# A change to a kernel

A Trainium2 kernel in raw Bass. Each change is traced through the code before it is run; then its result is given, and at the end why.

## The inputs

From the reference program:

~~~python
D_MODEL = 1024
BATCH = 1
SEQ = 256
DEPTH = 2
DEC_BATCH = 1
DEC_SEQ = 64
PAST_LEN = 512
CHUNK = 64
Q_BLOCK = 128
N_MIXERS = 2
N_DIFF_LAYERS = (DEPTH + 1) // 2
N_FOX_LAYERS = DEPTH // 2
DIFF_HEADS = 8
DIFF_HD = D_MODEL // (2 * DIFF_HEADS)
FOX_HEADS = 16
FOX_HD = D_MODEL // FOX_HEADS
N_GROUPS = 4
EXPERTS_PER_GROUP = 4
N_EXPERTS = N_GROUPS * EXPERTS_PER_GROUP
TOP_K_IN_GROUP = 2
D_EXPERT = 512
EPS = 1e-6
NEG_INF = -1e30
kernel_name = 'hybrid_diff_fox_hmoe_stream_step'
~~~

The reference program's inputs, by name, type and shape:

~~~text
x_prompt: float32 [1, 256, 1024]
x_sample: float32 [1, 64, 1024]
cache_diff_k: float32 [1, 1, 512, 8, 128]
cache_diff_v: float32 [1, 1, 512, 8, 128]
cache_fox_k: float32 [1, 1, 512, 16, 64]
cache_fox_v: float32 [1, 1, 512, 16, 64]
cache_fox_logf: float32 [1, 1, 512, 16]
norm_mix: float32 [2, 1024]
norm_ffn: float32 [2, 1024]
diff_w_in: float32 [1, 1024, 3072]
diff_w_out: float32 [1, 1024, 1024]
diff_q_norm: float32 [1, 64]
diff_k_norm: float32 [1, 64]
diff_lambda_q1: float32 [1, 64]
diff_lambda_k1: float32 [1, 64]
diff_lambda_q2: float32 [1, 64]
diff_lambda_k2: float32 [1, 64]
diff_subln: float32 [1, 128]
fox_w_in: float32 [1, 1024, 4112]
fox_b_f: float32 [1, 16]
fox_w_out: float32 [1, 1024, 1024]
fox_q_norm: float32 [1, 64]
fox_k_norm: float32 [1, 64]
moe_w_group: float32 [2, 1024, 4]
moe_b_group: float32 [2, 4]
moe_w_expert: float32 [2, 1024, 16]
moe_b_expert: float32 [2, 16]
moe_w_gate: float32 [2, 16, 1024, 512]
moe_w_up: float32 [2, 16, 1024, 512]
moe_w_down: float32 [2, 16, 512, 1024]
~~~

## The kernel

This version passes the check below. Parts that the changes do not touch are left out, as marked.

~~~python
from contextlib import ExitStack
import math
import numpy as np
import concourse.bass as bass
from concourse import mybir
F32 = mybir.dt.float32
F32R = mybir.dt.float32r
I32 = mybir.dt.int32
ALU = mybir.AluOpType
ACT = mybir.ActivationFunctionType
AX = mybir.AxisListType.X
P = 128
D = 1024
SEQ, DEC, PAST = 256, 64, 512
TILES = 3
TOK = TILES * P
KB = D // P
HD = 64
PAIRS = D // P
FOX_HEADS = 16
GROUPS, PER_GROUP, EXPERTS = 4, 4, 16
F = 512
# ... lines 23 to 27 left out
ROWS = [128, 128, 64]
# ... lines 29 to 33 left out
IN_BLOCKS = [6, 8]
OUT_BLOCKS = D // F
BASE_IN, BASE_OUT, BASE_MOE = [0, 0], [0, 0], [0, 0]
_n = 0
for _l in range(2):
    BASE_IN[_l] = _n
    BASE_OUT[_l] = BASE_IN[_l] + 2 * IN_BLOCKS[_l]
# ... lines 41 to 46 left out
DT_BANK = [4, 7]
BACK = [5, 6, 3, 4, 2, 5]
LAST = [m for m in ORDER if m[1] < PER_GROUP]
C_ID, C_IOTA, C_TRI, C_BEFORE, C_AFTER, C_ONE = (i * P for i in range(6))
C_VALID = 6 * P
C_PRIO = C_VALID + TILES
C_WIDTH = C_PRIO + 4 + 1
# ... lines 54 to 70 left out
    for t, (keys, at, q0) in enumerate(zip(KEYS, BCOL, (0, P, PAST))):
# ... lines 72 to 76 left out
class Unit:
    def __init__(self, base, i, g=0):
        n = base + i
        self.slot, self.hslot, self.static = n % RAW, n % HI, n
        self.n = g * PER_LOOP + n
        self.arrivals = g * (16 * PER_LOOP // RAW) + 16 * (n // RAW + 1)
def build(nc, A):
    with ExitStack() as ctx:
        S = lambda name: ctx.enter_context(nc.semaphore(name))
        start = (nc.sbuf_base + 63) // 32 * 32
        at = [start]
        def sb(name, shape, dt=F32, offset=None):
            size = (int(np.prod(shape[1:])) * 4 + 31) // 32 * 32
            if offset is None:
                offset = at[0]
                at[0] += size
            return nc.alloc_sbuf_tensor_at(name, shape, dt, offset=offset)
# ... lines 94 to 98 left out
        cst = sb("cst", [P, C_WIDTH])
        ident = cst[:, C_ID:C_ID + P]
        iota = cst[:, C_IOTA:C_IOTA + P]
        tri = cst[:, C_TRI:C_TRI + P]
        before = cst[:, C_BEFORE:C_BEFORE + P]
        after = cst[:, C_AFTER:C_AFTER + P]
# ... lines 105 to 120 left out
        at[0] = own_at
# ... lines 122 to 128 left out
        at[0] = max(at[0], own_end)
# ... lines 130 to 140 left out
        hT_hi = sb("hT_hi", [P, KB, TOK], F32R, offset=region)
        hT_lo = sb("hT_lo", [P, KB, TOK], F32R, offset=region + 12288)
# ... lines 143 to 148 left out
        at[0] = region + 24576
# ... lines 150 to 168 left out
        at[0] = region
        xT_hi = sb("xT_hi", [P, KB, P], F32R)
        xT_lo = sb("xT_lo", [P, KB, P], F32R)
        pick = sb("pick", [P, TILES, P], F32R)
# ... lines 173 to 175 left out
        hidT_hi = sb("hidT_hi", [P, 4, P], F32R)
        hidT_lo = sb("hidT_lo", [P, 4, P], F32R)
# ... lines 178 to 183 left out
        assert at[0] <= h_at
        at[0] = h_at
        h2 = sb("h2", [P, TILES, D])
# ... lines 187 to 192 stand in the diff
        over_hT = sb("over_hT", [P, F])
        top = max(top, at[0])
# ... lines 195 to 209 left out
        ps = ctx.enter_context(nc.psum_tensor("ps", [P, 8, 512], F32))
        raw_ready = [S(f"raw_ready{i}") for i in range(RAW)]
        hi_ready, lo_ready, units_used = S("hi_ready"), S("lo_ready"), S("units_used")
# ... lines 213 to 225 left out
        per_layer = dict(
            sq0=3, rstd0=3, h_ready0=3, tr0=6, hi0=6, lo0=6, proj_done=12, low_moved=6, low_added=6, qk_sq=12, qk_ms=12, qk_r=4, qk_n1=12,
            qk_normed=12, qk_tr=12, qk_evac=12, v_copied=6, g_done=0, k_stored=16 * 2 * TILES, v_stored=16 * TILES,
            k_loaded0=64, k_loaded1=64, v_loaded0=64, v_loaded1=64,
            q_zeroed=1, bias_ready=8, alibi=16, past_tr=8, past_ev=8, scores_done=24, max_done=24, neg_done=24, exp_done=24,
# ... lines 231 to 237 stand in the diff
        OV = [{name: S(f"{name}{l}") for name in ("flag_ready", "over_load", "over_used", "over_act", "over_hid", "over_tr",
# ... lines 239 to 295 left out
        def _(sp):
# ... lines 297 to 308 left out
            for l in range(2):
# ... lines 310 to 323 left out
                sp.wait_ge(OV[l]["flag_ready"], 1)
                flag_v = sp.value_load(flag[0:1, 0:1])
                with sp.If(flag_v > 0):
                    with sp.Fori(0, EXPERTS) as e:
                        for t in range(TILES):
                            for j, (kind, half) in enumerate([("g", 0), ("g", 1), ("u", 0), ("u", 1), ("d", 0), ("d", 1)]):
                                sp.wait_ge(OV[l]["over_used"], e * 18 + 6 * t + j + 1)
# ... lines 331 to 338 stand in the diff
        def _(pool):
# ... lines 340 to 370 left out
            for l in range(2):
# ... lines 372 to 393 left out
                if l == 0:
                    for dst, src in head_vectors:
                        pool.dma_start(dst, src).then_inc(lam_loaded, 16)
                    pool.dma_start(dist[:, :], A["c_dist"]).then_inc(L["alibi"], 16)
# ... lines 398 to 403 stand in the diff
                    pool.tensor_tensor(rr[b % 2], ms[b % 2], neghalf[:, :], ALU.pow).then_inc(L["qk_r"], 1)
                    if b >= 2:
                        for t in range(TILES):
                            pool.wait_ge(L["qk_normed"], B["qk_normed"] + 3 * b + t + 1)
                            out = token_rows(K_OUT[l][0], K_OUT[l][1], t)[:, (b - 2) * F:(b - 1) * F]
# ... lines 409 to 454 left out
        def _(act):
            A_ = nc.scalar.activation
            def split_hi(U):
                act.wait_ge(raw_ready[U.slot], U.arrivals)
                if U.static >= HI:
                    act.wait_ge(units_used, U.n - HI + 1)
                A_(w_hi[:, U.hslot, :], w_raw[:, U.slot, :], ACT.Copy).then_inc(hi_ready, 1)
            def split_slab(base, k, g=0):
                for half in range(2):
                    split_hi(Unit(base, 2 * k + half, g))
            for l in range(2):
                B = BEFORE[l]
                for t in range(TILES):
# ... lines 468 to 470 left out
                            act.wait_ge(x_padded, 1)
# ... lines 472 to 480 stand in the diff
                    A_(dst, src, ACT.Copy).then_inc(L["hi0"], 1)
                split_slab(BASE_IN[l], 1)
                if l == 1:
                    act.wait_ge(fox["wf_loaded"], 16)
                    A_(w_f_hi[:, :, :], w_f[:, :, :], ACT.Copy).then_inc(fox["wf_hi"], 1)
                def evacuate_qk(b):
                    for t in range(TILES):
                        i = 3 * b + t
                        act.wait_ge(L["qk_tr"], B["qk_tr"] + i + 1)
                        bank = ps[:, 6 + i % 2, :].rearrange("p (k n) -> p k n", k=4)
# ... lines 491 to 500 left out
                for b in range(IN_BLOCKS[l]):
                    kind = in_kind(b)
                    split_hi(Unit(BASE_IN[l], 2 * b + 4))
                    for t in range(TILES):
                        wait_sum(act, B, "proj_done", BASE_IN[l], b, t)
                        n, src = ROWS[t], acc(b, t)
                        if t == 2:
# ... lines 508 to 521 left out
                            src = low_rows[:, b % 2, :]
                        if kind in "qk":
                            if b >= 2:
                                act.wait_ge(L["qk_tr"], B["qk_tr"] + 3 * (b - 2) + t + 1)
                            A_(qk[0:n, b % 2, t, :], src[0:n, :], ACT.Square).then_inc(L["qk_sq"], 1)
                        elif kind == "v":
                            A_(v_new[0:n, t, (b - 4) * F:(b - 3) * F], src[0:n, :], ACT.Copy).then_inc(L["v_copied"], 1)
                        else:
                            if b == 6 and t == 0:
# ... lines 531 to 537 stand in the diff
                    if l == 0 and b == 4:
                        act.wait_ge(lam_dots, 2)
                        A_(lamw[:, 2:4], lamw[:, 0:2], ACT.Exp).then_inc(lam_exps, 1)
                def alibi(p):
                    if p >= 2:
                        act.wait_ge(L["max_done"], B["max_done"] + 3 * (p - 2) + 3)
                    A_(bias[:, p % 2, :], dist[:, :], ACT.Copy, scale=2.0 ** -(p + 1)).then_inc(L["bias_ready"], 1)
# ... lines 545 to 549 left out
                def past_keys(p):
                    act.wait_ge(L["past_tr"], B["past_tr"] + p + 1)
                    A_(kT_past[:, p % 2, :], ps[:, 5, :], ACT.Copy).then_inc(L["past_ev"], 1)
                def exps(j, t):
                    act.wait_ge(L["neg_done"], B["neg_done"] + j + 1)
                    n = KEYS[t]
                    for c in range(2 if t < 2 else 1):
                        s = probs[:, j % 3, c * n:(c + 1) * n]
                        ins = A_(s, s, ACT.Exp, bias=nmx[:, j % 3, c:c + 1], scale=SCALE, accum_out=sm[:, j % 3, c:c + 1])
                    ins.then_inc(L["exp_done"], 1)
                def copy_dT(j, p, t):
# ... lines 561 to 563 left out
                    bank, q = ps[:, DT_BANK[j % 2], :], (DEC if l == 0 else P)
                    if t < 2:
                        n = KEYS[t] * (1 if l == 0 else 2)
                        A_(dT[:, j % 2, 0:n], bank[:, 0:n], ACT.Copy).then_inc(L["dT_copied"], 1)
                    else:
# ... lines 569 to 580 stand in the diff
                    if t == 1 and p + 1 < PAIRS:
                        past_keys(p + 1)
# ... lines 583 to 593 left out
                for i in range(2 * TILES):
                    t, half = divmod(i, 2)
                    act.wait_ge(L["o_tr"], B["o_tr"] + i + 1)
                    dst, src = hi_part(oT_hi, i)
# ... lines 598 to 615 left out
                for t in range(TILES):
                    for half in range(2):
                        i = 2 * t + half
                        act.wait_ge(L["tr1"], B["tr1"] + i + 1)
                        A_(h2T[:, 4 * half:4 * half + 4, t * P:(t + 1) * P], ps[:, i, :].rearrange("p (k n) -> p k n", k=4), ACT.Copy).then_inc(L["ev1"], 1)
                for t in range(TILES):
                    A_(h2_hi[:, t, :], h2[:, t, :], ACT.Copy).then_inc(L["h2hi"], 1)
                split_hi(Unit(BASE_OUT[l], 7))
                act.wait_ge(L["logit_sb"], B["logit_sb"] + 1)
                A_(ge, gd, ACT.Exp).then_inc(L["gexp"], 1)
                def silu(order, e, g):
                    wait_matrix(act, l, order, ("g", e), g)
# ... lines 628 to 639 stand in the diff
                    for m, (kind, e) in enumerate(order):
                        ahead = not (last and m >= len(order) - 2 and l == 1)
                        late = last and m >= len(order) - 2
                        if ahead and not late:
                            split_hi(Unit(BASE_MOE[l], 2 * (m + 4), g))
                        if kind == "g":
# ... lines 646 to 655 stand in the diff
                                A_(y_hi[:, i * F:(i + 1) * F], ps[:, 3 + i, :], ACT.Copy).then_inc(L["y_hi"], 1)
                        if ahead and not (last and m == len(order) - 1):
# ... lines 658 to 663 stand in the diff
                silu(FIRST, 0, 0)
                split_slab(BASE_MOE[l], 2)
                split_slab(BASE_MOE[l], 3)
                with act.Fori(0, GROUPS - 1) as g:
# ... lines 668 to 671 left out
                with act.If(flag_v > 0):
                    with act.Fori(0, EXPERTS) as e:
                        for t in range(TILES):
                            act.wait_ge(OV[l]["over_used"], e * 18 + 6 * t + 3)
                            A_(act_g[:, :], ps[:, 0, :], ACT.Silu).then_inc(OV[l]["over_act"], 1)
                            act.wait_ge(OV[l]["over_tr"], e * TILES + t + 1)
                            A_(over_hT[:, :], ps[:, 2, :], ACT.Copy).then_inc(OV[l]["over_ht"], 1)
                            act.wait_ge(OV[l]["over_x"], e * TILES + t + 1)
        @block.tensor
        def _(pe):
            mm, tr = nc.tensor.matmul, nc.tensor.transpose
            def split_mm(out, a_hi, a_lo, b_hi, b_lo, start, stop):
# ... lines 684 to 689 stand in the diff
                return hi, lo
            def transposes(B, src, ready, done, counts=(1, 2, 3), tiles=range(TILES)):
# ... lines 692 to 698 left out
            def project(B, base, b, a_hi, a_lo, low, done, free, last_transposes):
                for half in range(2):
                    U = Unit(base, 2 * b + half)
                    pe.wait_ge(lo_ready, U.n + 1)
                    hi, lo = unit_parts(U, F)
                    for t in range(TILES):
# ... lines 705 to 710 left out
                        for k in range(4):
                            kb = 4 * half + k
# ... lines 713 to 716 left out
                            else:
                                mm(acc(b, t), a_hi[:, kb, ts], hi[:, k, :], start=(kb == 0), stop=False)
                                ins = mm(acc(b, t), a_hi[:, kb, ts], lo[:, k, :], start=False, stop=(kb == KB - 1))
                        if half == 1 and t < TILES - 1:
                            ins.then_inc(L[done], 1)
                    ins.then_inc(units_used, 1)
            pe.wait_ge(const_loaded, 16)
# ... lines 724 to 729 stand in the diff
                    pe.wait_ge(fox["wf_lo"], 1)
                    for t in range(TILES):
                        for kb in range(KB):
# ... lines 733 to 783 left out
                its = list(items())
# ... lines 785 to 791 stand in the diff
                            pe.wait_ge(L["dT_copied"], B["dT_copied"] + 3 * (p - 2) + 3)
                    for i in range(PTILES):
                        ins = tr(ps[:, 5, i * P:(i + 1) * P], k_past[:, p % 2, i, :], ident)
                    ins.then_inc(L["past_tr"], 1)
# ... lines 796 to 802 left out
                def scores(j, p, t):
# ... lines 804 to 807 left out
                    if t < 2:
                        n = KEYS[t]
                        for c in range(2):
                            out = ps[:, s + c, 0:n]
                            cs = slice(c * HD, (c + 1) * HD)
# ... lines 813 to 824 left out
                def probs_T(j, p, t):
# ... lines 826 to 831 left out
                    pr, bank = probs[:, j % 3, :], ps[:, DT_BANK[j % 2], :]
# ... lines 833 to 845 left out
                def values(j, p, t):
# ... lines 847 to 854 left out
                    for m, (c0, w) in enumerate(members):
# ... lines 856 to 861 left out
                        else:
                            q = DEC if l == 0 else P
                            for kb in range(PTILES):
                                mm(out, d[:, kb * q + m * DEC:kb * q + m * DEC + DEC], v_past[:, p % 2, kb, c0:c0 + w], start=(kb == 0), stop=False)
                            ins = mm(out, d[0:DEC, PTILES * q + m * DEC:PTILES * q + m * DEC + DEC],
# ... lines 867 to 881 stand in the diff
                    if j + 2 < len(its):
# ... lines 883 to 909 left out
                for t in range(TILES):
                    for s in range(t):
                        mm(ps[:, 7, 4 * t:4 * t + 4], ones, ohv[:, s, :], start=(s == 0), stop=False)
                    ins = mm(ps[:, 7, 4 * t:4 * t + 4], before, ohv[:, t, :], start=(t == 0), stop=True)
                    if t == TILES - 1:
                        ins.then_inc(L["ranks"], 1)
                pe.wait_ge(L["h2lo"], B["h2lo"] + TILES)
# ... lines 917 to 929 stand in the diff
                    for t in range(TILES):
                        ins = tr(ps[:, 7, t * P:(t + 1) * P], pick[:, t, :].bitcast(F32), ident)
                    ins.then_inc(L["slot_done"], 1)
                def into(m, bank, g):
                    for half in range(2):
                        U = Unit(BASE_MOE[l], 2 * m + half, g)
                        pe.wait_ge(lo_ready, U.n + 1)
                        hi, lo = unit_parts(U, F)
                        for k in range(4):
                            kb = 4 * half + k
# ... lines 940 to 946 stand in the diff
                        pe.wait_ge(lo_ready, U.n + 1)
                        hi, lo = unit_parts(U, D)
                        for k in range(2):
# ... lines 950 to 958 stand in the diff
                        pe.wait_ge(L["pickT_taken"], B["pickT_taken"] + g + 1)
                    for k in range(4):
# ... lines 961 to 969 stand in the diff
                        mm(ps[:, BACK[i], :], pickT[:, t, :], y_hi[:, cs], start=True, stop=False)
                        mm(ps[:, BACK[i], :], pickT[:, t, :], y_lo[:, cs], start=False, stop=True).then_inc(L["back_done"], 1)
                def moe_round(order, g):
                    last = order is LAST
                    for m, (kind, e) in enumerate(order):
                        if kind == "g":
                            pe.wait_ge(L["silu_done"], B["silu_done"] + g * 4 + e)
                            if e == PER_GROUP:
                                pe.wait_ge(L["x_lo"], B["x_lo"] + g * 2 + 4)
                            into(2 + m, 0, g)
# ... lines 980 to 998 stand in the diff
                slots(0)
                into(1, 1, 0)
                with pe.Fori(0, GROUPS - 1) as g:
# ... lines 1002 to 1005 left out
                with pe.If(flag_v > 0):
                    pe.sem_inc(OV[l]["over_used"], 1)
                    with pe.Fori(0, EXPERTS) as e:
                        for t in range(TILES):
# ... lines 1010 to 1012 left out
                            for j in range(4):
                                pe.wait_ge(OV[l]["over_load"], e * 288 + 16 * (6 * t + j + 1))
                                bank, half = divmod(j, 2)
                                for k in range(4):
                                    kb = 4 * half + k
# ... lines 1018 to 1024 left out
                            for j in range(2):
                                pe.wait_ge(OV[l]["over_load"], e * 288 + 16 * (6 * t + 4 + j + 1))
                                for k in range(2):
                                    fb = 2 * j + k
# ... lines 1029 to 1034 left out
        def _(dve):
            v = nc.vector
            def split_lo(U):
                dve.wait_ge(hi_ready, U.n + 1)
                v.tensor_tensor(w_lo[:, U.slot, :], w_raw[:, U.slot, :], w_hi[:, U.hslot, :].bitcast(F32), ALU.subtract).then_inc(lo_ready, 1)
            def split_slab(base, k, g=0):
                for half in range(2):
                    split_lo(Unit(base, 2 * k + half, g))
            def norm(B, rstd_name, which, l, dst, done, tiles=range(TILES)):
                for t in tiles:
                    dve.wait_ge(L[rstd_name], B[rstd_name] + t + 1)
                    v.scalar_tensor_tensor(dst[:, t, :], x[:, t, :], rstd[:, t:t + 1], gain[:, which, :], ALU.mult, ALU.mult).then_inc(L[done], 1)
            v.memset(x[DEC:P, 2, :], 0.0).then_inc(x_padded, 1)
            for l in range(2):
# ... lines 1049 to 1057 stand in the diff
                    v.tensor_tensor(lo_part(hT_hi, hT_lo, i), src, hi.bitcast(F32), ALU.subtract).then_inc(L["lo0"], 1)
                split_slab(BASE_IN[l], 1)
                if l == 1:
                    v.tensor_copy(pick_heads[:, :, :].rearrange("h p (c n) -> h (p c) n", c=2),
                                  ident[0:FOX_HEADS, 0:FOX_HEADS].unsqueeze(2).to_broadcast([FOX_HEADS, FOX_HEADS, DEC])).then_inc(fox["heads_ready"], 1)
                    dve.wait_ge(fox["wf_hi"], 1)
                    v.tensor_tensor(w_f_lo[:, :, :], w_f[:, :, :], w_f_hi[:, :, :].bitcast(F32), ALU.subtract).then_inc(fox["wf_lo"], 1)
# ... lines 1065 to 1084 left out
                def offsets_lo():
# ... lines 1086 to 1089 left out
                    v.scalar_tensor_tensor(off_lo[:, 320:832], ps[0:FOX_HEADS, 6, 0:512], 1.0 / SCALE, off_hi[:, 320:832].bitcast(F32),
                                           ALU.mult, ALU.subtract).then_inc(fox["off_lo"], 1)
                def add_low(b):
                    dve.wait_ge(L["low_moved"], B["low_moved"] + b + 1)
                    low = low_rows[:, b % 2, :]
                    v.tensor_tensor(low, low, acc(b, 2)[0:DEC, :], ALU.add).then_inc(L["low_added"], 1)
                for b in range(IN_BLOCKS[l]):
                    kind = in_kind(b)
# ... lines 1098 to 1104 stand in the diff
                    if kind in "qk":
                        for t in range(TILES):
# ... lines 1107 to 1115 left out
                        for t in range(TILES):
                            n = ROWS[t]
                            src = acc(b, t) if t < 2 else low_rows[:, b % 2, :]
# ... lines 1119 to 1128 left out
                    if l == 0 and b == 4:
# ... lines 1130 to 1137 left out
                        link(dve, "dve", v.tensor_copy(lamw[0:HD, 6:7], ones[0:HD, 0:1]))
                        link(dve, "dve", v.tensor_copy(lamw[HD:P, 6:7], lamw[HD:P, 5:6]))
# ... lines 1140 to 1146 stand in the diff
                        dve.wait_ge(L["bias_ready"], B["bias_ready"] + p + 1)
                    else:
# ... lines 1149 to 1155 left out
                    for c in range(members):
                        src = flat[:, 0:n] if t == 2 else ps[:, s + c, 0:n]
# ... lines 1158 to 1183 left out
                def take_o(j, p, t):
                    dve.wait_ge(L["pv_done"], B["pv_done"] + j + 1)
                    n = ROWS[t]
                    cs = slice(p * P, (p + 1) * P)
# ... lines 1188 to 1202 left out
                if l == 1:
                    dve.wait_ge(L["g_done"], B["g_done"] + 6)
                row_max(*its[0])
# ... lines 1206 to 1211 stand in the diff
                    if j + 2 < len(its):
                        row_max(*its[j + 2])
# ... lines 1214 to 1220 left out
                for i in range(2 * TILES):
                    t, half = divmod(i, 2)
                    dve.wait_ge(L["o_hi"], B["o_hi"] + i + 1)
                    hi, src = hi_part(oT_hi, i)
# ... lines 1225 to 1243 left out
                if l == 0:
                    dve.wait_ge(small_loaded, 16 * SMALL)
# ... lines 1246 to 1254 stand in the diff
                def first_of(dst, vals, top_):
                    K(v.tensor_tensor(t4, vals, b4(top_), ALU.is_equal))
# ... lines 1257 to 1262 left out
                K(v.tensor_reduce(gmx, gl, AX, ALU.max))
# ... lines 1264 to 1270 stand in the diff
                K(v.tensor_scalar(pos, t4b, -1.0, None, ALU.add))
                def build_pick(g):
                    K_ = v.tensor_copy(pos_g[:, :], pos[:, :, bass.ds(g, 1)].rearrange("p t g -> p (t g)"))
                    K_.then_inc(L["pos_copied"], 1)
                    dve.wait_ge(L["pos_copied"], B["pos_copied"] + g + 1)
                    for t in range(TILES):
                        ins = v.tensor_scalar(pick[:, t, :], iota, pos_g[:, t:t + 1], None, ALU.is_equal)
                    ins.then_inc(L["pick_ready"], 1)
# ... lines 1279 to 1284 stand in the diff
                K(v.tensor_tensor(t16[:, 0:24], t16[:, 0:24], t16[:, 24:48], ALU.add))
# ... lines 1286 to 1291 left out
                v.tensor_tensor(dv, v2, v1, ALU.subtract).then_inc(L["logit_sb"], 1)
                def gate_weights():
# ... lines 1294 to 1308 left out
                    v.tensor_tensor(gates_hl[:, :, 4:8], gate4, gates_hl[:, :, 0:4].bitcast(F32), ALU.subtract).then_inc(L["routed"], 1)
                def hidden(order, e, g):
                    wait_matrix(dve, l, order, ("u", e), g)
                    dve.wait_ge(L["silu_done"], B["silu_done"] + g * 4 + e + 1)
# ... lines 1313 to 1322 stand in the diff
                        xs = slice(4 * i, 4 * i + 4)
                        v.tensor_tensor(xT_lo[:, xs, :].rearrange("p k n -> p (k n)"), ps[:, 5 + i, :],
                                        xT_hi[:, xs, :].rearrange("p k n -> p (k n)").bitcast(F32), ALU.subtract).then_inc(L["x_lo"], 1)
                def take_gates(g, first=False):
                    dve.wait_ge(L["slot_done"], B["slot_done"] + g + 1)
                    if not first:
                        dve.wait_ge(L["hid_done"], B["hid_done"] + g * 4)
                    v.tensor_reduce(slot_gate[:, :], ps[:, 7, 384:392].rearrange("p (a e) -> p e a", a=2), AX, ALU.add).then_inc(L["slot_gated"], 1)
# ... lines 1331 to 1335 left out
                        v.tensor_tensor(xs, xs, ps[:, BACK[i], :], ALU.add).then_inc(L["x_added"], 1)
                def take_pickT():
                    v.tensor_copy(pickT[:, :, :].rearrange("p t n -> p (t n)"), ps[:, 7, 0:384]).then_inc(L["pickT_taken"], 1)
                def moe_round(order, g):
                    last = order is LAST
                    for m, (kind, e) in enumerate(order):
# ... lines 1342 to 1347 left out
                        if (kind, e) in (("g", 1), ("g", 2), ("g", 3)):
                            hidden_lo(e - 1, g)
                        if (kind, e) == ("u", 1) and not last:
                            build_pick(g + 1)
                        if (kind, e) == ("u", 3) and not last:
# ... lines 1353 to 1359 stand in the diff
                                cs = slice(i * F, (i + 1) * F)
                                v.tensor_tensor(y_lo[:, cs], ps[:, 3 + i, :], y_hi[:, cs].bitcast(F32), ALU.subtract).then_inc(L["y_lo"], 1)
                        if (kind, e) == ("u", PER_GROUP):
# ... lines 1363 to 1429 left out
~~~

## The check

Each version is built for the chip and then run in the instruction-level simulator with its race detector on. The run must end, and the outputs must be finite and agree with the reference within bounds. A version can fail by a data race, a semaphore race, a deadlock, NaN or inf, wrong values, a read of memory that it has not written, or a refusal by the build. The simulator fills memory that was never written with NaN and refuses most reads of bytes that still belong to an earlier tile.

## Change 1, to the kernel above

~~~diff
--- before.py
+++ after.py
@@ -187,6 +187,11 @@
         h2_hi = sb("h2_hi", [P, TILES, D], F32R)
         h2_lo = sb("h2_lo", [P, TILES, D], F32R)
         h2T = sb("h2T", [P, KB, TOK])
+        slots_at = at[0]
+        x_slots = sb("x_slots", [P, D])
+        at[0] = slots_at
+        hidT_last_hi = sb("hidT_last_hi", [P, 4, P], F32R)
+        hidT_last_lo = sb("hidT_last_lo", [P, 4, P], F32R)
         y_hi = sb("y_hi", [P, D], F32R)
         y_lo = sb("y_lo", [P, D], F32R)
         over_w = sb("over_w", [P, UNIT])
@@ -231,7 +236,7 @@
             mixed=24, dT_done=24, dT_copied=24, pv_done=24, o_done=24, o_zeroed=1, o_sqd=24, o_r=24, o_normed=24, o_tr=6,
             o_hi=6, o_lo=6, out_done=4, low_out_moved=2, x_mid=6,
             sq1=3, rstd1=3, h_ready1=3, tr1=6, ev1=6, h2hi=3, h2lo=3, logits=1, logit_sb=2, gexp=2, onehot=1, ranks=2,
-            routed=1, pos_copied=4, pickT_taken=4, pick_ready=4, gathered=8, slot_done=4, slot_gated=4, x_hi=8, x_lo=8, silu_done=16, hid_done=16,
+            routed=1, pos_copied=4, pickT_taken=4, pick_ready=4, gathered=8, slots_copied=8, slots_tr=8, slot_done=4, slot_gated=4, x_hi=8, x_lo=8, silu_done=16, hid_done=16,
             hT_done=16, hT_hi=16, hT_lo=16, y_hi=8, y_lo=8, back_done=24, x_added=24)
         L = {name: S(name) for name in per_layer}
         BEFORE = [{name: l * n for name, n in per_layer.items()} for l in range(2)]
@@ -331,8 +336,8 @@
                                 sp.dma_start(over_w[:, :].rearrange("p (k n) -> p k n", n=F if kind != "d" else D),
                                              src_moe(l, e, kind, half)).then_inc(OV[l]["over_load"], 16)
                     sp.wait_ge(OV[l]["over_x"], EXPERTS * TILES)
-            sp.wait_ge(L["x_added"], 2 * 6 * GROUPS)
             for t in range(TILES):
+                sp.wait_ge(L["x_added"], 2 * 6 * GROUPS - 6 + 2 * t + 2)
                 sp.dma_start(token_rows(A["y_prompt"][0], A["y_sample"][0], t), x[0:ROWS[t], t, :]).then_inc(stores_done, 16)
             sp.wait_ge(stores_done, 16 * TILES)
         @block.gpsimd
@@ -398,6 +403,10 @@
                     pool.dma_start(gain[:, 1, :], A["norm_ffn"][0, :].partition_broadcast(P)).then_inc(gain_loaded[0][1], 16)
                     pool.wait_ge(L["h_ready0"], B["h_ready0"] + TILES)
                     pool.dma_start(gain[:, 0, :], A["norm_mix"][1, :].partition_broadcast(P)).then_inc(gain_loaded[1][0], 16)
+                pool.wait_ge(L["tr0"], B["tr0"] + 2 * TILES)
+                pool.wait_ge(L["q_zeroed"], B["q_zeroed"] + 1)
+                pool.memset(o[DEC:P, 2, :], 0.0).then_inc(L["o_zeroed"], 1)
+                pool.wait_ge(L["o_zeroed"], B["o_zeroed"] + 1)
                 for b in range(4):
                     pool.wait_ge(L["qk_ms"], B["qk_ms"] + 3 * b + 3)
                     link(pool, "pool", pool.tensor_scalar(ms[b % 2], ms[b % 2], 1.0 / HD, EPS, ALU.mult, ALU.add))
@@ -472,9 +481,9 @@
                     else:
                         act.wait_ge(L["x_added"], 6 * GROUPS - 6 + 2 * t + 2)
                     A_(h[:, t, :], x[:, t, :], ACT.Square, accum_out=ss[:, t:t + 1]).then_inc(L["sq0"], 1)
-                if l == 0:
-                    split_slab(0, 0)
                 for i in range(2 * TILES):
+                    if l == 0 and i == 4:
+                        split_slab(0, 0)
                     t, half = divmod(i, 2)
                     act.wait_ge(L["tr0"], B["tr0"] + i + 1)
                     dst, src = hi_part(hT_hi, i)
@@ -531,7 +540,8 @@
                                 act.wait_ge(L["qk_tr"], B["qk_tr"] + 12)
                                 act.wait_ge(L["k_stored"], B["k_stored"] + 16 * 2 * TILES)
                             A_(gate[0:n, t, (b - 6) * F:(b - 5) * F], src[0:n, :], ACT.Sigmoid).then_inc(L["g_done"], 1)
-                    split_hi(Unit(BASE_IN[l], 2 * b + 5))
+                    if b < IN_BLOCKS[l] - 1:
+                        split_hi(Unit(BASE_IN[l], 2 * b + 5))
                     if l == 1 and b == 0:
                         act.wait_ge(fox["f_z"], 1)
                         A_(lf[:, 2, :], lf[:, 1, :], ACT.Exp, scale=-1.0).then_inc(fox["f_exp"], 1)
@@ -569,12 +579,15 @@
                         A_(dT[:, j % 2, 0:4 * q], bank[:, 0:4 * q], ACT.Copy)
                         A_(dT[0:DEC, j % 2, 4 * q:5 * q], new_keys_T(j, l), ACT.Copy).then_inc(L["dT_copied"], 1)
                 its = list(items())
-                past_keys(0)
                 if l == 0:
                     act.wait_ge(L["alibi"], B["alibi"] + 16)
+                    act.wait_ge(units_used, Unit(BASE_OUT[l], 0).n)
                     alibi(0)
+                past_keys(0)
+                exps(0, 0)
+                if l == 0:
                     alibi(1)
-                exps(0, 0)
+                split_hi(Unit(BASE_OUT[l], 3))
                 for j, p, t in its:
                     if j + 1 < len(its):
                         exps(j + 1, its[j + 1][2])
@@ -628,12 +641,16 @@
                     if order is not FIRST:
                         act.wait_ge(L["hid_done"], B["hid_done"] + g * 4 + e)
                     A_(act_g[:, :], ps[:, 0, :], ACT.Silu).then_inc(L["silu_done"], 1)
-                def hidden_hi(e, g):
+                def hidden_hi(e, g, dst=hidT_hi):
                     act.wait_ge(L["hT_done"], B["hT_done"] + g * 4 + e + 1)
-                    A_(hidT_hi[:, :, :].rearrange("p k n -> p (k n)"), ps[:, 2, :], ACT.Copy).then_inc(L["hT_hi"], 1)
+                    A_(dst[:, :, :].rearrange("p k n -> p (k n)"), ps[:, 2, :], ACT.Copy).then_inc(L["hT_hi"], 1)
+                def copy_gathered(g):
+                    for i in range(2):
+                        act.wait_ge(L["gathered"], B["gathered"] + g * 2 + i + 1)
+                        A_(x_slots[:, i * F:(i + 1) * F], ps[:, 5 + i, :], ACT.Copy).then_inc(L["slots_copied"], 1)
                 def gathered_hi(g):
                     for i in range(2):
-                        act.wait_ge(L["gathered"], B["gathered"] + g * 2 + i + 1)
+                        act.wait_ge(L["slots_tr"], B["slots_tr"] + g * 2 + i + 1)
                         A_(xT_hi[:, 4 * i:4 * i + 4, :].rearrange("p k n -> p (k n)"), ps[:, 5 + i, :], ACT.Copy).then_inc(L["x_hi"], 1)
                 def moe_round(order, g):
                     last = order is LAST
@@ -646,10 +663,12 @@
                             silu(order, e, g)
                         if (kind, e) in (("g", 1), ("g", 2), ("g", 3)):
                             hidden_hi(e - 1, g)
+                        if (kind, e) == ("g", 3) and not last:
+                            copy_gathered(g + 1)
                         if (kind, e) == ("u", 3) and not last:
                             gathered_hi(g + 1)
                         if (kind, e) == ("d", 2):
-                            hidden_hi(3, g)
+                            hidden_hi(3, g, hidT_last_hi if last else hidT_hi)
                         if (kind, e) == ("d", 3):
                             wait_matrix(act, l, order, ("d", 3), g)
                             for i in range(2):
@@ -658,6 +677,7 @@
                             if late:
                                 split_hi(Unit(BASE_MOE[l], 2 * (m + 4), g))
                             split_hi(Unit(BASE_MOE[l], 2 * (m + 4) + 1, g))
+                copy_gathered(0)
                 gathered_hi(0)
                 act.wait_ge(L["logit_sb"], B["logit_sb"] + 2)
                 A_(e2, dv, ACT.Exp).then_inc(L["gexp"], 1)
@@ -684,6 +704,9 @@
                 mm(out, a_hi, b_hi, start=start, stop=False)
                 mm(out, a_hi, b_lo, start=False, stop=False)
                 return mm(out, a_lo, b_hi, start=False, stop=stop)
+            def stay_busy(bank, n):
+                for _ in range(n):
+                    mm(ps[:, bank, 0:256], ident, cst[:, 0:256], start=True, stop=True)
             def unit_parts(U, n):
                 hi = w_hi[:, U.hslot, :].rearrange("p (k n) -> p k n", n=n)
                 lo = w_lo[:, U.slot, :].rearrange("p (k n) -> p k n", n=n)
@@ -724,6 +747,8 @@
             for l in range(2):
                 B = BEFORE[l]
                 transposes(B, h, "h_ready0", "tr0", tiles=(0, 1))
+                if l == 0:
+                    stay_busy(6, 5)
                 def last_in():
                     transposes(B, h, "h_ready0", "tr0", tiles=(2,))
                 def forget_logits():
@@ -785,7 +810,7 @@
                 def past_keys(p):
                     pe.wait_ge(L[f"k_loaded{p % 2}"], B["k_loaded0"] + 16 * (p // 2 + 1))
                     if p == 0:
-                        (pe.wait_ge(L["v_copied"], B["v_copied"] + 6) if l == 0 else pe.wait_ge(L["g_done"], B["g_done"] + 6))
+                        pe.wait_ge(L["low_added"], B["low_added"] + IN_BLOCKS[l])
                     else:
                         pe.wait_ge(L["past_ev"], B["past_ev"] + p)
                         if l == 1 and p >= 2:
@@ -867,15 +892,17 @@
                                      v_new[0:DEC, 2, col + c0:col + c0 + w], start=False, stop=True)
                     ins.then_inc(L["pv_done"], 1)
                 pe.wait_ge(L["qk_evac"], B["qk_evac"] + 12)
-                past_keys(0)
-                if l == 1:
-                    pe.wait_ge(L["g_done"], B["g_done"] + 6)
-                else:
-                    pe.wait_ge(L["v_copied"], B["v_copied"] + 6)
+                stay_busy(7, 2)
+                last_block = ("v_copied", B["v_copied"] + 3) if l == 0 else ("g_done", B["g_done"] + 3)
                 if l == 1:
                     pe.wait_ge(fox["heads_ready"], 1)
+                pe.wait_ge(L[last_block[0]], last_block[1])
                 scores(*its[0])
+                pe.wait_ge(L[last_block[0]], last_block[1] + 1)
                 scores(*its[1])
+                past_keys(0)
+                pe.wait_ge(L[last_block[0]], last_block[1] + 3)
+                stay_busy(7, 3)
                 for j, p, t in its:
                     if t == 1 and p + 1 < PAIRS:
                         past_keys(p + 1)
@@ -917,13 +944,18 @@
                 def gather(g):
                     pe.wait_ge(L["pick_ready"], B["pick_ready"] + g + 1)
                     for i in range(2):
+                        for t in range(TILES):
+                            for part, src in enumerate((h2_hi, h2_lo)):
+                                ins = mm(ps[:, 5 + i, :], pick[:, t, :], src[:, t, i * F:(i + 1) * F],
+                                         start=(t == 0 and part == 0), stop=(t == TILES - 1 and part == 1))
+                        ins.then_inc(L["gathered"], 1)
+                def transpose_slots(g):
+                    for i in range(2):
+                        pe.wait_ge(L["slots_copied"], B["slots_copied"] + g * 2 + i + 1)
                         for k in range(4):
-                            kb = 4 * i + k
-                            for t in range(TILES):
-                                for part, src in enumerate((h2_hi, h2_lo)):
-                                    ins = mm(ps[:, 5 + i, k * P:(k + 1) * P], src[:, t, kb * P:(kb + 1) * P], pick[:, t, :],
-                                             start=(t == 0 and part == 0), stop=(t == TILES - 1 and part == 1))
-                        ins.then_inc(L["gathered"], 1)
+                            c = (4 * i + k) * P
+                            ins = tr(ps[:, 5 + i, k * P:(k + 1) * P], x_slots[:, c:c + P], ident)
+                        ins.then_inc(L["slots_tr"], 1)
                 def slots(g):
                     for t in range(TILES):
                         mm(ps[:, 7, 384:392], pick[:, t, :], gates_hl[:, t, :], start=(t == 0), stop=(t == TILES - 1))
@@ -940,7 +972,7 @@
                             ins = split_mm(ps[:, bank, :], xT_hi[:, kb, :], xT_lo[:, kb, :], hi[:, k, :], lo[:, k, :],
                                            start=(kb == 0), stop=(kb == KB - 1))
                         ins.then_inc(units_used, 1)
-                def down(m, e, g):
+                def down(m, e, g, between=None, a_hi=hidT_hi, a_lo=hidT_lo):
                     pe.wait_ge(L["hT_lo"], B["hT_lo"] + g * 4 + e + 1)
                     for half in range(2):
                         U = Unit(BASE_MOE[l], 2 * m + half, g)
@@ -950,9 +982,11 @@
                             fb = 2 * half + k
                             for c in range(2):
                                 cs = slice(c * F, (c + 1) * F)
-                                ins = split_mm(ps[:, 3 + c, :], hidT_hi[:, fb, :], hidT_lo[:, fb, :], hi[:, k, cs], lo[:, k, cs],
+                                ins = split_mm(ps[:, 3 + c, :], a_hi[:, fb, :], a_lo[:, fb, :], hi[:, k, cs], lo[:, k, cs],
                                                start=(e == 0 and fb == 0), stop=(e == 3 and fb == 3))
                         ins.then_inc(units_used, 1)
+                        if half == 0 and between is not None:
+                            between()
                 def hidden_T(e, g):
                     pe.wait_ge(L["hid_done"], B["hid_done"] + g * 4 + e + 1)
                     if e == 0:
@@ -961,9 +995,10 @@
                         ins = tr(ps[:, 2, k * P:(k + 1) * P], hid[:, k * P:(k + 1) * P], ident)
                     ins.then_inc(L["hT_done"], 1)
                 def back(g):
-                    pe.wait_ge(L["y_lo"], B["y_lo"] + g * 2 + 2)
                     for i in range(2 * TILES):
                         t, c = divmod(i, 2)
+                        if i < 2:
+                            pe.wait_ge(L["y_lo"], B["y_lo"] + g * 2 + i + 1)
                         if i == 5:
                             pe.wait_ge(L["x_added"], B["x_added"] + g * 6 + 1)
                         cs = slice(c * F, (c + 1) * F)
@@ -980,19 +1015,24 @@
                         elif kind == "u":
                             into(2 + m, 1, g)
                         else:
-                            down(2 + m, e, g)
+                            early = last and e == 2
+                            parts = (hidT_last_hi, hidT_last_lo) if last and e == 3 else (hidT_hi, hidT_lo)
+                            down(2 + m, e, g, (lambda: hidden_T(3, g)) if early else None, *parts)
                         if (kind, e) in (("g", 1), ("g", 2), ("g", 3)):
                             hidden_T(e - 1, g)
+                        if (kind, e) == ("g", 3) and not last:
+                            gather(g + 1)
                         if (kind, e) == ("u", 3) and not last:
-                            gather(g + 1)
+                            transpose_slots(g + 1)
                             slots(g + 1)
-                        if (kind, e) == ("d", 2):
+                        if (kind, e) == ("d", 2) and not last:
                             hidden_T(3, g)
                     back(g)
                 gather(0)
                 for s in range(TILES):
                     ins = mm(ps[:, 7, 12:16], ones, ohv[:, s, :], start=(s == 0), stop=(s == TILES - 1))
                 ins.then_inc(L["ranks"], 1)
+                transpose_slots(0)
                 pe.wait_ge(L["x_lo"], B["x_lo"] + 2)
                 into(0, 0, 0)
                 pe.wait_ge(L["routed"], B["routed"] + 1)
@@ -1049,9 +1089,9 @@
                 B = BEFORE[l]
                 dve.wait_ge(gain_loaded[l][0], 16)
                 norm(B, "rstd0", 0, l, h, "h_ready0")
-                if l == 0:
-                    split_slab(0, 0)
                 for i in range(2 * TILES):
+                    if l == 0 and i == 4:
+                        split_slab(0, 0)
                     t, half = divmod(i, 2)
                     dve.wait_ge(L["hi0"], B["hi0"] + i + 1)
                     hi, src = hi_part(hT_hi, i)
@@ -1098,7 +1138,8 @@
                     split_lo(Unit(BASE_IN[l], 2 * b + 4))
                     if kind in "vg":
                         add_low(b)
-                        split_lo(Unit(BASE_IN[l], 2 * b + 5))
+                        if b < IN_BLOCKS[l] - 1:
+                            split_lo(Unit(BASE_IN[l], 2 * b + 5))
                     if l == 0 and b == 0:
                         dve.wait_ge(qk_gains_loaded, 16 * 4)
                         dve.wait_ge(halves_ready, 2)
@@ -1140,7 +1181,6 @@
                         link(dve, "dve", v.tensor_tensor(ident2[:, :], ident[:, 0:HD], ident[:, HD:P], ALU.add))
                         link(dve, "dve", v.tensor_copy(ident_r[:, :], ident[:, 0:FOX_HEADS]))
                 its = list(items())
-                v.memset(o[DEC:P, 2, :], 0.0).then_inc(L["o_zeroed"], 1)
                 def row_max(j, p, t):
                     dve.wait_ge(L["scores_done"], B["scores_done"] + j + 1)
                     if l == 0:
@@ -1206,6 +1246,8 @@
                 row_max(*its[1])
                 dve.wait_ge(L["o_zeroed"], B["o_zeroed"] + 1)
                 for j, p, t in its:
+                    if j == 1:
+                        split_lo(Unit(BASE_OUT[l], 3))
                     if j >= 2:
                         take_o(*its[j - 2])
                     mix(j, p, t)
@@ -1246,9 +1288,11 @@
                 norm(B, "rstd1", 1, l, h2, "h_ready1", tiles=(0,))
                 add_out(1, 2)
                 norm(B, "rstd1", 1, l, h2, "h_ready1", tiles=(1, 2))
-                for t in range(TILES):
+                def low_parts(t):
                     dve.wait_ge(L["h2hi"], B["h2hi"] + t + 1)
                     v.tensor_tensor(h2_lo[:, t, :], h2[:, t, :], h2_hi[:, t, :].bitcast(F32), ALU.subtract).then_inc(L["h2lo"], 1)
+                low_parts(0)
+                low_parts(1)
                 K = lambda ins: link(dve, "dve", ins)
                 b4 = lambda ap: ap.unsqueeze(2).to_broadcast([P, 3, 4])
                 prio3 = prio.unsqueeze(1).to_broadcast([P, 3, 4])
@@ -1264,7 +1308,7 @@
                 v.tensor_tensor(gd, gl, b4(gmx), ALU.subtract).then_inc(L["logit_sb"], 1)
                 first_of(oh, gl, gmx)
                 v.tensor_tensor(oh, oh, b4(valid), ALU.mult).then_inc(L["onehot"], 1)
-                dve.wait_ge(L["onehot"], B["onehot"] + 1)
+                low_parts(2)
                 dve.wait_ge(L["ranks"], B["ranks"] + 1)
                 K(v.tensor_tensor(t4, ps[:, 7, 0:12].rearrange("p (t g) -> p t g", t=3), oh, ALU.mult))
                 K(v.tensor_tensor(t4b, t4, oh, ALU.add))
@@ -1279,6 +1323,7 @@
                 build_pick(0)
                 K(v.tensor_reduce(rank, t4, AX, ALU.add))
                 K(v.tensor_scalar(over, rank, float(CAP), None, ALU.is_ge))
+                dve.wait_ge(L["onehot"], B["onehot"] + 1)
                 for gi in range(GROUPS):
                     K(v.tensor_tensor(t16[:, 12 * gi:12 * gi + 12].rearrange("p (t e) -> p t e", t=3), lg[:, :, 4 + 4 * gi:8 + 4 * gi],
                                       oh[:, :, gi:gi + 1].to_broadcast([P, 3, 4]), ALU.mult))
@@ -1313,10 +1358,10 @@
                     dve.wait_ge(L["slot_gated"], B["slot_gated"] + g + (2 if e == PER_GROUP else 1))
                     ge_ = slot_gate[:, e % PER_GROUP:e % PER_GROUP + 1]
                     v.scalar_tensor_tensor(hid[:, :], act_g[:, :], ge_, ps[:, 1, :], ALU.mult, ALU.mult).then_inc(L["hid_done"], 1)
-                def hidden_lo(e, g):
+                def hidden_lo(e, g, hi=hidT_hi, lo=hidT_lo):
                     dve.wait_ge(L["hT_hi"], B["hT_hi"] + g * 4 + e + 1)
-                    v.tensor_tensor(hidT_lo[:, :, :].rearrange("p k n -> p (k n)"), ps[:, 2, :],
-                                    hidT_hi[:, :, :].rearrange("p k n -> p (k n)").bitcast(F32), ALU.subtract).then_inc(L["hT_lo"], 1)
+                    v.tensor_tensor(lo[:, :, :].rearrange("p k n -> p (k n)"), ps[:, 2, :],
+                                    hi[:, :, :].rearrange("p k n -> p (k n)").bitcast(F32), ALU.subtract).then_inc(L["hT_lo"], 1)
                 def gathered_lo(g):
                     for i in range(2):
                         dve.wait_ge(L["x_hi"], B["x_hi"] + g * 2 + i + 1)
@@ -1353,7 +1398,10 @@
                             gathered_lo(g + 1)
                             take_gates(g + 1)
                         if (kind, e) == ("d", 2):
-                            hidden_lo(3, g)
+                            if last:
+                                hidden_lo(3, g, hidT_last_hi, hidT_last_lo)
+                            else:
+                                hidden_lo(3, g)
                         if (kind, e) == ("d", 3):
                             for i in range(2):
                                 dve.wait_ge(L["y_hi"], B["y_hi"] + g * 2 + i + 1)
~~~

### Trace

1. Hunks in order.
- SBUF: adds `x_slots` [128,1024]; `hidT_last_hi`/`hidT_last_lo` (2048 bytes each per partition) lie over its 4096 bytes.
- `per_layer`: adds `slots_copied=8`, `slots_tr=8`.
- SP: the `x_added` wait moves to one per tile.
- Pool: takes the memset of `o[DEC:P, 2, :]`, behind `tr0` and `q_zeroed`.
- ACT: `split_slab(0, 0)` moves to i == 4; unit 2b+5 of the last block moves into attention as `Unit(BASE_OUT[l], 3)`; `alibi`, `past_keys`, `exps` reordered; `copy_gathered` reads banks 5, 6; `hidden_hi` takes `dst`.
- PE: `stay_busy` on banks 6, 7; `past_keys(0)` waits `low_added` and follows two `scores`; `gather` swaps operands; `transpose_slots` is new; `down` gains `between`; `back` waits per half.
- DVE: the same split moves; its memset leaves; `low_parts(2)` replaces the `onehot` wait, which moves below `build_pick(0)`; `hidden_lo` takes parts.

2. Counts. `copy_gathered` and `transpose_slots` run for group 0, then for g+1 in three loop trips: 4 x 2 = 8 each, as declared. SP waits 44, 46, 48; `x_added` i = 2t+1 of the last round of layer 1 is 24+18+2t+2, so each store follows its tile's two adds.

3. Split order. The last block has 2b+5 = 2·IN_BLOCKS+3, and `BASE_OUT = BASE_IN + 2*IN_BLOCKS`, so it is the same unit. No other split is printed between, so `hi_ready` and `lo_ready` keep their order. ACT's wait `units_used >= n-HI+1` depends on HI, which is left out. At i == 4, PE needs unit 0 before `last_in` transposes tile 2; ACT splits units 0, 1 before waiting `tr0` 5, and DVE before waiting `hi0` 5. No cycle forms.

4. Pool memset. `tr0 >= B+6` means PE has read all of `h`. The increment of `q_zeroed` is left out, so whether it precedes `qk_r` cannot be traced. One `o_zeroed` increment per layer remains, and DVE still waits on it before `take_o`.

5. `stay_busy`. Operands are fp32 SBUF, the output is 256 columns of one bank, `const_loaded` is already waited. `stay_busy(6, 5)` follows tiles 0, 1, whose banks come from left-out lines; the `ev1` copy uses `ps[:, i, :]` with i 0..3 for those tiles. `stay_busy(7, 2)` follows `qk_evac >= B+12`, which ends the reads of `6 + i % 2`. `acc` is left out, so bank 7's use by the last block is not traced. `stay_busy(7, 3)` precedes every `probs_T`, so `DT_BANK` readers come later.

6. Attention entry. Layer 0 `v_copied`: block 4 gives 1..3, block 5 gives 4..6. `scores(its[0])` waits only 3, `scores(its[1])` 4. The score banks `s` and `acc` are left out. `bias` is now written after `units_used >= BASE_OUT`, that is all projection units. `past_keys(0)` on bank 5 waits `low_added`; `low_added=6` against `IN_BLOCKS[1]=8` is consistent, since `B` is only used for l ≤ 1 and layer 0 adds 6. Cycle test: ACT `alibi(0)`, DVE `row_max(0)`, DVE `row_max(1)` needs `bias_ready >= p+1` with p = 0, ACT `past_keys(0)` needs PE `past_keys(0)`, which needs no DVE attention work. No cycle in the printed lines.

7. Banks 5, 6 in MoE. Trip g: PE `gather(g+1)` after ("g",3) waits `pick_ready`. DVE's `build_pick(g+1)` at ("u",1) follows its earlier adds out of `BACK` banks 5, 6 on its queue. ACT copies after `gathered`; `transpose_slots` overwrites bank 5+i after `slots_copied` i+1; ACT `gathered_hi` waits `slots_tr`; DVE reads after `x_hi`. Each bank has one engine at a time. `xT_hi` is overwritten after `slots_tr`, which PE raises after `into` of ("u",3). `x_slots` is rewritten after `gathered`, raised by a matmul behind the earlier transposes; the Trainium skill, page "PSUM — Partial Sum Buffer", states that matmuls start and complete in program order. The accumulation has one `start` per bank.

8. Alias. `hidT_last_*` is written in LAST after `hT_done`, far behind `transpose_slots(3)`. Layer 1's `copy_gathered(0)` follows a new `gathered`. The early `hidden_T(3, g)` writes bank 2 after `down` waited `hT_lo >= g*4+3`, so bank 2's readers are finished, and half 1 of `down` keeps reading `hidT_hi` while ACT writes the other buffer. `hid_done` for e = 3 needs ("u",3) earlier in `ORDER`, which is left out. `back`: BACK[0], BACK[1] are 5, 6; bank 3 comes at i = 2, after both `y_lo` waits.

9. The `onehot` wait. DVE now runs:
`v.tensor_tensor(oh, oh, b4(valid), ALU.mult).then_inc(L["onehot"], 1)`, then `low_parts(2)`, then `dve.wait_ge(L["ranks"], B["ranks"] + 1)`, then `K(v.tensor_tensor(t4, ps[:, 7, 0:12]..., oh, ALU.mult))`.
Is the read of `oh` ordered after its write? The Trainium skill, page "VectorE: DVE Perf Modes", warns that a same-engine read-after-write needs a semaphore. `ranks` value B+1 is raised by PE's last matmul, which reads `ohv`, the same one-hot by name and shape (3 tiles x 4). PE's wait in front of that loop is left out; the only printed consumer of `onehot=1` is DVE's own later wait. If PE waits there, the chain write, `onehot`, matmul, `ranks`, DVE wait orders the read. The later explicit wait sits before the `t16` reads. No printed line breaks the chain.

10. `low_parts(2)` moved. It waits `h2hi >= B+3`, which ACT raises after the six `ev1` copies and before its `logit_sb` wait, so nothing circular arises. PE waits `h2lo >= B+3` after raising `ranks`, and DVE raises it before waiting `ranks`. `h2` tile 2 was written by DVE `norm`; the order runs through `tr1`, ACT's `ev1` wait and `h2hi`.

11. Operand legality. `pick` is float32r as stationary operand, `h2_hi` float32r moving with 512 columns, output one bank; `slots` already has `pick` stationary. `x_slots` is fp32 with fp32 `ident`, fully written by two 512-column copies before the transposes. One-hot selection of hi+lo gives the same sums, and the transpose is exact. The section from `h_at` that holds `h2` grows by 4096 bytes; the total cannot be formed.

12. Semaphores. Two more are allocated. `per_layer` shows about 70 names, plus `OV` twice, `fox` and `raw_ready`; the full count is left out.

13. Weighing. No fault follows from the printed lines. The open places are the relaxed waits before `scores`, bank 7 under `stay_busy(7, 2)`, and step 9, each resting on left-out lines. The riskiest traceable new access is the in-place reuse of banks 5, 6 by `transpose_slots`, closed by `pe.wait_ge(L["slots_copied"], B["slots_copied"] + g * 2 + i + 1)`. The forecast is a pass, with a data race as the likeliest alternative.

Verdict before the run: it passes the check (chance of passing: 62 in 100).

### Result

The version passed the check.

## Why change 1 passed

A near version failed with a data race:

~~~text
RaceCondition: Single-core race (core 0)
WRITE(hidT_hi_105) without proper synchronization with prior op READ(hidT_hi_105) which is PE instruction #2214, but this WRITE is only synchronized with PE instructions through #2203.
Prior Instruction I-4540 :  PE Matmult out=[dt.float32@ps_set+2048:[[4096, 128], [1, 512]]] in=[dt.float32r@w_lo_50_set+3584:[[12288, 128], [1, 512]], dt.float32r@hidT_hi_105_set+384:[[512, 128], [1, 128]]] start_tensor_calc=False stop_tensor_calc=False tile_size=(128, 128) tile_position=(0, 0) 
[cut]
~~~

From that version to this one:

~~~diff
--- before.py
+++ after.py
@@ -188,5 +188,9 @@
         h2_lo = sb("h2_lo", [P, TILES, D], F32R)
         h2T = sb("h2T", [P, KB, TOK])
+        slots_at = at[0]
         x_slots = sb("x_slots", [P, D])
+        at[0] = slots_at
+        hidT_last_hi = sb("hidT_last_hi", [P, 4, P], F32R)
+        hidT_last_lo = sb("hidT_last_lo", [P, 4, P], F32R)
         y_hi = sb("y_hi", [P, D], F32R)
         y_lo = sb("y_lo", [P, D], F32R)
@@ -638,7 +642,7 @@
                         act.wait_ge(L["hid_done"], B["hid_done"] + g * 4 + e)
                     A_(act_g[:, :], ps[:, 0, :], ACT.Silu).then_inc(L["silu_done"], 1)
-                def hidden_hi(e, g):
+                def hidden_hi(e, g, dst=hidT_hi):
                     act.wait_ge(L["hT_done"], B["hT_done"] + g * 4 + e + 1)
-                    A_(hidT_hi[:, :, :].rearrange("p k n -> p (k n)"), ps[:, 2, :], ACT.Copy).then_inc(L["hT_hi"], 1)
+                    A_(dst[:, :, :].rearrange("p k n -> p (k n)"), ps[:, 2, :], ACT.Copy).then_inc(L["hT_hi"], 1)
                 def copy_gathered(g):
                     for i in range(2):
@@ -665,5 +669,5 @@
                             gathered_hi(g + 1)
                         if (kind, e) == ("d", 2):
-                            hidden_hi(3, g)
+                            hidden_hi(3, g, hidT_last_hi if last else hidT_hi)
                         if (kind, e) == ("d", 3):
                             wait_matrix(act, l, order, ("d", 3), g)
@@ -969,5 +973,5 @@
                                            start=(kb == 0), stop=(kb == KB - 1))
                         ins.then_inc(units_used, 1)
-                def down(m, e, g, between=None):
+                def down(m, e, g, between=None, a_hi=hidT_hi, a_lo=hidT_lo):
                     pe.wait_ge(L["hT_lo"], B["hT_lo"] + g * 4 + e + 1)
                     for half in range(2):
@@ -979,5 +983,5 @@
                             for c in range(2):
                                 cs = slice(c * F, (c + 1) * F)
-                                ins = split_mm(ps[:, 3 + c, :], hidT_hi[:, fb, :], hidT_lo[:, fb, :], hi[:, k, cs], lo[:, k, cs],
+                                ins = split_mm(ps[:, 3 + c, :], a_hi[:, fb, :], a_lo[:, fb, :], hi[:, k, cs], lo[:, k, cs],
                                                start=(e == 0 and fb == 0), stop=(e == 3 and fb == 3))
                         ins.then_inc(units_used, 1)
@@ -1013,5 +1017,6 @@
                         else:
                             early = last and e == 2
-                            down(2 + m, e, g, (lambda: hidden_T(3, g)) if early else None)
+                            parts = (hidT_last_hi, hidT_last_lo) if last and e == 3 else (hidT_hi, hidT_lo)
+                            down(2 + m, e, g, (lambda: hidden_T(3, g)) if early else None, *parts)
                         if (kind, e) in (("g", 1), ("g", 2), ("g", 3)):
                             hidden_T(e - 1, g)
@@ -1354,8 +1359,8 @@
                     ge_ = slot_gate[:, e % PER_GROUP:e % PER_GROUP + 1]
                     v.scalar_tensor_tensor(hid[:, :], act_g[:, :], ge_, ps[:, 1, :], ALU.mult, ALU.mult).then_inc(L["hid_done"], 1)
-                def hidden_lo(e, g):
+                def hidden_lo(e, g, hi=hidT_hi, lo=hidT_lo):
                     dve.wait_ge(L["hT_hi"], B["hT_hi"] + g * 4 + e + 1)
-                    v.tensor_tensor(hidT_lo[:, :, :].rearrange("p k n -> p (k n)"), ps[:, 2, :],
-                                    hidT_hi[:, :, :].rearrange("p k n -> p (k n)").bitcast(F32), ALU.subtract).then_inc(L["hT_lo"], 1)
+                    v.tensor_tensor(lo[:, :, :].rearrange("p k n -> p (k n)"), ps[:, 2, :],
+                                    hi[:, :, :].rearrange("p k n -> p (k n)").bitcast(F32), ALU.subtract).then_inc(L["hT_lo"], 1)
                 def gathered_lo(g):
                     for i in range(2):
@@ -1394,5 +1399,8 @@
                             take_gates(g + 1)
                         if (kind, e) == ("d", 2):
-                            hidden_lo(3, g)
+                            if last:
+                                hidden_lo(3, g, hidT_last_hi, hidT_last_lo)
+                            else:
+                                hidden_lo(3, g)
                         if (kind, e) == ("d", 3):
                             for i in range(2):
~~~

The most fragile place is the last MoE round. With `early = last and e == 2`, `between()` issues `hidden_T(3, g)` after half 0 of `down`, so `hT_done` rises while half 1 still has 2 x 2 x 3 = 12 matmuls to run on `hidT_hi` and `hidT_lo`. ACT's `hidden_hi` waits only on `hT_done`.

The near version's message names the read: `hidT_hi` at +384 is `fb` = 3, `ps` at +2048 is bank 4 (`c` = 1), and the other operand is `w_lo`. That is the 11th of the 12 matmuls, which matches #2214 if #2203 is the last transpose. The writing instruction is cut from the message, but the message names `hidT_hi` as the tensor written, `hidden_hi` is its only printed writer, and `hidden_hi(3, g)` of the last round is the one write to it that the diff redirects.

The rule comes from the message: a write must be synchronized with every prior read of its bytes by another engine. In the original kernel `hidden_T(3, g)` followed the whole `down`, so `hT_done` covered those reads; the Trainium skill, "PSUM — Partial Sum Buffer", states that matmuls complete in program order.

Here `hidden_hi(3, g, hidT_last_hi if last else hidT_hi)` and `hidden_lo(3, g, hidT_last_hi, hidT_last_lo)` write other buffers, and `parts` hands them to the last `down`. They lie over `x_slots`, whose last readers in the layer, the final `transpose_slots`, precede `hidden_T(3, g)` on PE. A run on the chip: not run.

The trace in hindsight. The forecast was right. Step 8 decided it: half 1 of `down` reads `hidT_hi` while ACT writes the other buffer. Step 13 ranked the reuse of banks 5, 6 as riskiest and omitted this place, where the near version failed. Step 12 is false in "about 70 names": the printed `per_layer` holds 80. Steps 3, 4, 5, 6 and 9 rested on left-out lines, step 9 on a guess that PE waits on `onehot`; step 7 leaned on DVE queue order for the left-out adds from `BACK`. The pass settles, for the simulator only, the relaxed waits before `scores`, bank 7 under `stay_busy(7, 2)` and the read of `oh`.

To carry over. When a producer step is hoisted into the middle of a matmul loop, list the matmuls still to issue after its semaphore rises, and check that the engines released by it write none of their operands. If a second buffer is aliased in to solve this, find the last reader of the bytes it lies over.
